# A change to a kernel

A Trainium2 kernel in Tile for eight cores. Each change is traced through the code before it is run; then its result is given, and at the end why.

## The inputs

From the reference program:

~~~python
D_MODEL = 1024
BATCH = 1
SEQ = 1024
DEPTH = 2
N_META = 16
D_CONV = 512
CONV_A_WIDTH = 3
DN_HEADS = 4
DN_HEAD_DIM = 128
DN_DIM = DN_HEADS * DN_HEAD_DIM
DN_CONV_WIDTH = 4
DN_CHUNK = 64
D_MIX = D_CONV + DN_DIM
IN_DIM = 3 * D_CONV + 4 * DN_DIM + 2 * DN_HEADS
SWA_HEADS = 16
SWA_KV_HEADS = 4
SWA_HEAD_DIM = 64
SWA_WINDOW = 128
SWA_BLOCK = 128
D_FF = 2816
FFN_CONV_WIDTH = 3
EPS = 1e-6
N_EVEN = (DEPTH + 1) // 2
N_ODD = DEPTH // 2
kernel_name = "hybrid_shortconv_gdn_swa_convffn_meta"
_drawn_inputs = setup_float32
def setup_float32(seed: int = 0) -> dict:
    key = jax.random.key(0)
    ks = jax.random.split(key, 24)
    nrm = lambda k, s, scale: jax.random.normal(k, s, jnp.float32) * scale
    gain = lambda k, s: 1.0 + 0.05 * jax.random.normal(k, s, jnp.float32)
    dt = jnp.exp(jax.random.uniform(ks[7], (N_EVEN, DN_HEADS), jnp.float32, np.log(1e-3), np.log(1e-1)))
    return {
        "x": nrm(ks[0], (BATCH, SEQ, D_MODEL), 1.0),
        "meta_tokens": nrm(ks[1], (N_META, D_MODEL), 1.0),
        "attn_norm_w": gain(ks[2], (DEPTH, D_MODEL)),
        "ffn_norm_w": gain(ks[3], (DEPTH, D_MODEL)),
        "mix_w_in": nrm(ks[4], (N_EVEN, D_MODEL, IN_DIM), D_MODEL ** -0.5),
        "conv_a_w": nrm(ks[5], (N_EVEN, CONV_A_WIDTH, D_CONV), CONV_A_WIDTH ** -0.5),
        "dn_conv_w": nrm(ks[6], (N_EVEN, DN_CONV_WIDTH, 3 * DN_DIM), DN_CONV_WIDTH ** -0.5),
        "dn_a_log": jnp.log(jax.random.uniform(ks[8], (N_EVEN, DN_HEADS), jnp.float32, 1.0, 16.0)),
        "dn_dt_bias": dt + jnp.log(-jnp.expm1(-dt)),
        "dn_norm_w": gain(ks[9], (N_EVEN, DN_HEAD_DIM)),
        "mix_w_out": nrm(ks[10], (N_EVEN, D_MIX, D_MODEL), D_MIX ** -0.5),
        "swa_wq": nrm(ks[11], (N_ODD, D_MODEL, SWA_HEADS * SWA_HEAD_DIM), D_MODEL ** -0.5),
        "swa_wk": nrm(ks[12], (N_ODD, D_MODEL, SWA_KV_HEADS * SWA_HEAD_DIM), D_MODEL ** -0.5),
        "swa_wv": nrm(ks[13], (N_ODD, D_MODEL, SWA_KV_HEADS * SWA_HEAD_DIM), D_MODEL ** -0.5),
        "swa_q_norm_w": gain(ks[14], (N_ODD, SWA_HEAD_DIM)),
        "swa_k_norm_w": gain(ks[15], (N_ODD, SWA_HEAD_DIM)),
        "swa_sinks": nrm(ks[16], (N_ODD, SWA_HEADS), 0.5),
        "swa_wo": nrm(ks[17], (N_ODD, SWA_HEADS * SWA_HEAD_DIM, D_MODEL), (SWA_HEADS * SWA_HEAD_DIM) ** -0.5),
        "ffn_w_up": nrm(ks[18], (DEPTH, D_MODEL, 2 * D_FF), D_MODEL ** -0.5),
        "ffn_conv_w": nrm(ks[19], (DEPTH, FFN_CONV_WIDTH, D_FF), FFN_CONV_WIDTH ** -0.5),
        "ffn_w_down": nrm(ks[20], (DEPTH, D_FF, D_MODEL), D_FF ** -0.5),
    }
def setup_float32(seed=0):
    import zlib
    import numpy as np
    out = dict(_drawn_inputs(seed))
    spreads = {}
    factors = {'swa_q_norm_w': 8.0, 'swa_k_norm_w': 8.0, 'swa_sinks': 8.0}
    for name, (base, spread) in spreads.items():
        noise = np.random.default_rng([zlib.crc32(name.encode()), seed]).standard_normal(out[name].shape)
        drawn = base * np.exp(spread * noise) if base else spread * noise
        out[name] = __import__('jax').numpy.asarray(drawn.astype(out[name].dtype))
    for name, factor in factors.items():
        out[name] = (out[name] * factor).astype(out[name].dtype)
    return out
def setup_inputs():
    return {k: jnp.asarray(v).astype(jnp.bfloat16) for k, v in setup_float32(0).items()}
~~~

## The kernel

This version passes the check below. Parts that the changes do not touch are left out, as marked.

~~~python
import numpy as np
import ml_dtypes
from concourse import mybir, bass
from concourse.libnrt import PhysicalAddress, get_dma_mask_from_physical, logical_to_physical_core_id
from concourse.kernels.custom_comms.operand import DstId, remote_transfer
BF = mybir.dt.bfloat16
F16 = mybir.dt.float16
F32 = mybir.dt.float32
AF = mybir.ActivationFunctionType
OP = mybir.AluOpType
GROUPS = [list(range(8))]
EPS = 1e-6
T = 520
C = 104
NCH = 5
HALO0 = 10
W0 = T + HALO0
HF = 8
EXT = 144
KW = 247
CAXES = ("core_b", "hbm")
NEG = -1e30
def input_shard_spec():
    return {
        "conv_a_w": (None, None, CAXES),
# ... lines 26 to 35 left out
    }
def _tables():
    bf = ml_dtypes.bfloat16
    ident = np.eye(128, dtype=bf)
# ... lines 40 to 68 left out
    sm = np.zeros((8, 128, 2), dtype=np.float32)
    sm[4:, :, 0] = 1.0
    sm[:4, :, 1] = 1.0
    return consts, triu, am, sm.reshape(8 * 128, 2)
def _send(tc, cc, sem, plan):
    for arm in tc.SwitchCoreId([mybir.EngineType.Pool], n=512):
        base = arm.logical - arm.logical % 8
        me = arm.logical % 8
        taken = 0
        trs = []
        todo = plan(me)
        order = sorted(range(len(todo)), key=lambda q: (todo[q][0] // 4 == me // 4))
        for q in order:
            dr, ne, src, dst = todo[q]
            pd = logical_to_physical_core_id((base + dr) % 128, arm.node_id_4 & 1, trn_type="TRN2")
            free = get_dma_mask_from_physical(arm.pa.phys, pd) & ~taken
            es = [e for e in range(16) if free >> e & 1][:ne]
            assert len(es) == ne, (me, dr, hex(free))
            m = sum(1 << e for e in es)
            taken |= m
            pa = PhysicalAddress.from_phys(pd)
            trs.append(remote_transfer(dst_ids=[DstId(rid=pa.rid, pnc=pa.pnc)], dma_engine_mask=m,
                                       remote_sem=sem.sem, src=src, dst=dst))
        if trs:
            cc.remote_dma_fused(trs)
def kernel(tc, ins, outs):
    nc = tc.nc
    consts_np, triu_np, am_np, sm_np = _tables()
    d_const = nc.inline_tensor(consts_np, name="k_const")
    d_triu = nc.inline_tensor(triu_np.reshape(128, -1), name="k_triu")
# ... lines 99 to 101 left out
    cc_ = pid % 4
    ss_ = pid // 4
    with tc.sbuf_pool(name="sb", bufs=1) as sb, tc.psum_pool(name="pp", bufs=1) as pp:
        stack = [sb]
        opened = {}
        def push(name):
            cm_ = tc.sbuf_pool(name=name, bufs=1, reuse_waits="tile")
            opened[name] = cm_
            stack.append(cm_.__enter__())
        def pop(name):
            stack.pop()
            opened[name].__exit__(None, None, None)
        def st(name, shape, dt=F16, **kw):
            return stack[-1].tile(shape, dt, name=name, **kw)
        def P2(name="p2"):
            return pp.tile([128, 2, 512], F32, name=name, tag="p2", bufs=3)
        def P1(name="p1", dt=F32):
            return pp.tile([128, 512 if dt == F32 else 1024], dt, name=name, tag="p1", bufs=2)
# ... lines 120 to 135 left out
        res = st("res", [128, 2, T], F32)
        id16 = st("id16", [128, 128])
        con = st("con", [128, 3 * 128 + 9 * C], BF)
        tri = st("tri", [128, 2, C], F32)
        sm = st("sm", [128, 2], F32)
        NR = 70
        pr = st("pr", [NR, 128], BF)
        prm = st("prm", [128, NR], F32)
        gsc = st("gsc", [C, 2], BF)
        snk = st("snk", [C, 4], BF)
        wout = st("wout", [128, 4, 2, 256], BF)
        wup = [st("wup0", [128, 8, 2, 704], BF), None]
        wdn = [st("wdn0", [128, 6, 4, 256], BF), None]
        onesF = st("onesF", [4, 128], F32)
        nc.gpsimd.memset(onesF[:], 1.0)
        eps4 = st("eps4", [128, 1], F32)
        nc.gpsimd.memset(eps4[:], 4 * EPS)
        push("pA0")
        hnT = st("hnT", [128, 8, W0])
        win = st("win", [128, 8, 7, 128], BF)
        wba = st("wba", [128, 8, 2], BF)
        dgc = st("dgc", [128, 15, 128], BF)
        xr = st("xr", [106, 5, 256], BF)
        push("pA1")
        x = ins["x"][0]
        meta = ins["meta_tokens"]
        dma = nc.sync.dma_start
        xt = st("xt", [106, 5, 1024], BF)
        fA = st("fA", [26, 1024], BF)
        fB = st("fB", [26, 1024], BF)
        nc.vector.memset(fA[:], 0.0)
        dma(out=xt[:, 1:5, :], in_=x[bass.ds(ss_ * 520 + 80, 424), :].rearrange("(t p) d -> p t d", p=106))
        dma(out=fA[10:26, :], in_=meta[:, :])
        dma(out=fB[:], in_=x[494:520, :])
        dma(out=xt[26:106, 0, :], in_=x[bass.ds(ss_ * 520, 80), :])
        dma(out=sm[:], in_=d_sm[bass.ds(pid * 128, 128), :])
        dma(out=con[:], in_=d_const[:, :])
        ident = con[:, 0:128]
        blk = con[:, 128:256]
        ones = con[:, 256:384]
        cm = con[:, 384:].rearrange("p (n c) -> p n c", n=9)
        dma(out=tri[:].rearrange("p a b -> p (a b)"), in_=d_triu[:, :])
        nc.gpsimd.memset(pr[:], 0.0)
        dma(out=pr[0:8, :], in_=ins["attn_norm_w"][0].rearrange("(k p) -> k p", p=128))
        dma(out=pr[8:10, :], in_=ins["ffn_norm_w"][0, bass.ds(cc_ * 256, 256)].rearrange("(k p) -> k p", p=128))
        dma(out=pr[10:12, :], in_=ins["attn_norm_w"][1, bass.ds(cc_ * 256, 256)].rearrange("(k p) -> k p", p=128))
        dma(out=pr[12:14, :], in_=ins["ffn_norm_w"][1, bass.ds(cc_ * 256, 256)].rearrange("(k p) -> k p", p=128))
        dma(out=pr[14:17, :], in_=ins["conv_a_w"][0])
        for g in range(3):
            dma(out=pr[17 + 4 * g:21 + 4 * g, :], in_=ins["dn_conv_w"][0][:, bass.ds(cc_ * 128 + 512 * g, 128)])
        dma(out=pr[29:30, :], in_=ins["dn_norm_w"][:, :])
        dma(out=pr[30:31, 0:64], in_=ins["swa_q_norm_w"][:, :])
        dma(out=pr[30:31, 64:128], in_=ins["swa_q_norm_w"][:, :])
        dma(out=pr[31:32, 0:64], in_=ins["swa_k_norm_w"][:, :])
        dma(out=pr[31:32, 64:128], in_=ins["swa_k_norm_w"][:, :])
        for l in range(2):
            for tp in range(3):
                r0 = 32 + 18 * l + 6 * tp
                dma(out=pr[r0:r0 + 5, :], in_=ins["ffn_conv_w"][l, tp, 0:640].rearrange("(k p) -> k p", p=128))
                dma(out=pr[r0 + 5:r0 + 6, 0:64], in_=ins["ffn_conv_w"][l, tp:tp + 1, 640:704])
        dma(out=gsc[:, 0:1], in_=ins["dn_a_log"][0:1, :].broadcast_to([C, 1]))
        dma(out=gsc[:, 1:2], in_=ins["dn_dt_bias"][0:1, :].broadcast_to([C, 1]))
        dma(out=snk[:], in_=ins["swa_sinks"][0:1, :].broadcast_to([C, 4]))
        wi = ins["mix_w_in"][0]
        wiv = wi[:, 0:3584].rearrange("(k p) (g f) -> p k g f", p=128, g=7)
        for g in (4, 3, 5, 0, 2, 1, 6):
            dma(out=win[:, :, g, :], in_=wiv[:, :, g, bass.ds(cc_ * 128, 128)])
        wbv = wi[:, 3584:3592].rearrange("(k p) (g f) -> p k g f", p=128, g=2)
        dma(out=wba[:, :, 0:1], in_=wbv[:, :, 0, bass.ds(cc_, 1)])
        dma(out=wba[:, :, 1:2], in_=wbv[:, :, 1, bass.ds(cc_, 1)])
        wov = ins["mix_w_out"][0].rearrange("(i c p) d -> p c i d", p=128, i=2)
        for i in range(2):
            dma(out=wout[:, :, i, :], in_=wov[:, :, i, :])
        def load_ffn(l):
            v = ins["ffn_w_up"][l].rearrange("(k p) (g f) -> p k g f", p=128, g=2)
            for k in range(8):
                dma(out=wup[l][:, k], in_=v[:, k, :, bass.ds(cc_ * 704, 704)])
            for q in range(4):
                col = ((pid + (1 + q)) % 4) * 256
                dma(out=wdn[l][:, 0:5, q, :],
                    in_=ins["ffn_w_down"][l, 0:640, bass.ds(col, 256)].rearrange("(k p) d -> p k d", p=128))
                dma(out=wdn[l][0:64, 5, q, :], in_=ins["ffn_w_down"][l, 640:704, bass.ds(col, 256)])
        load_ffn(0)
        with tc.collective(
            replica_groups=GROUPS,
            shared_outs=[rS[:], rBig[:], rR1[:]] + [t[:] for t in hx[:2] + hq + he + heq],
            sems=12,
        ) as cc:
            sems = list(cc.sems)
            def ag(src, dst_of, n_eng=4):
                return lambda r: [(4 * (r // 4) + j, n_eng, src, dst_of(r % 4)) for j in range(4)]
            V, A, PE, G = nc.vector, nc.scalar, nc.tensor, nc.gpsimd
            def rsq(o, i, **kw):
                A.activation(o, i, AF.Ln, **kw)
                A.activation(o, o, AF.Exp, scale=-0.5)
            V.tensor_scalar(out=fB[:], in0=fB[:], scalar1=sm[0:26, 0:1], scalar2=None, op0=OP.mult)
            V.scalar_tensor_tensor(out=xt[0:26, 0, :], in0=fA[:], scalar=sm[0:26, 1:2], in1=fB[:], op0=OP.mult, op1=OP.add)
            V.tensor_copy(id16[:], ident)
            ptp = P1("ptp", BF)
            PE.transpose(ptp[:, 0:NR], pr[:], ident[0:NR, 0:NR])
            V.tensor_copy(prm[:], ptp[:, 0:NR])
            V.tensor_scalar(out=prm[:, 30:31], in0=prm[:, 30:31], scalar1=0.125, scalar2=None, op0=OP.mult)
            ssq0 = st("ssq0", [106, 5], F32)
            junk = st("junk", [128, 1024])
            junk2 = st("junk2", [128, 1024])
            for t in (1, 2, 3, 4, 0):
                if t in (1, 3, 0):
                    A.activation(junk[0:106, :], xt[:, t, :], AF.Square, accum_out=ssq0[:, t:t + 1])
                else:
                    V.scalar_tensor_tensor(out=junk2[0:106, :], in0=xt[:, t, :], scalar=1.0, in1=xt[:, t, :],
                                           op0=OP.mult, op1=OP.mult, accum_out=ssq0[:, t:t + 1])
            rs0 = st("rs0", [106, 5], F32)
            V.tensor_scalar(out=rs0[:], in0=ssq0[:], scalar1=1.0 / 1024, scalar2=EPS, op0=OP.mult, op1=OP.add)
            rsq(rs0[:], rs0[:])
            xn = st("xn", [106, 5, 1024])
            for t in range(5):
                V.tensor_scalar(out=xn[:, t, :], in0=xt[:, t, :], scalar1=rs0[:, t:t + 1], scalar2=None, op0=OP.mult)
            for k in range(8):
                p = P1("pt", F16)
                for t in range(5):
                    PE.transpose(p[:, 106 * t:106 * t + 106], xn[:, t, 128 * k:128 * k + 128], id16[0:106, 0:106])
                if k % 2:
                    V.tensor_scalar(out=hnT[:, k, :], in0=p[:, 0:W0], scalar1=prm[:, k:k + 1], scalar2=None, op0=OP.mult)
                else:
                    A.activation(hnT[:, k, :], p[:, 0:W0], AF.Copy, scale=prm[:, k:k + 1])
            dma(out=xr[:], in_=xt[:, :, bass.ds(cc_ * 256, 256)])
            pop("pA1")
            push("pA2")
            def proj(g):
                p = P2(f"pj{g}")
                for hf in range(2):
                    for k in range(8):
                        PE.matmul(p[:, hf, 0:265], lhsT=win[:, k, g, :], rhs=hnT[:, k, 265 * hf:265 * hf + 265],
                                  start=(k == 0), stop=(k == 7))
                return p
            for q in range(15):
                col = 17 + q if q < 12 else 14 + (q - 12)
                G.tensor_scalar(out=dgc[:, q, :], in0=ident, scalar1=prm[:, col:col + 1], scalar2=None, op0=OP.mult)
            def conv(src, q0, taps):
                p = P2("pcv")
                for hf in range(2):
                    for tp in range(taps):
                        o = HALO0 - (taps - 1) + tp + 260 * hf
                        PE.matmul(p[:, hf, 0:260], lhsT=dgc[:, q0 + tp, :], rhs=src[:, o:o + 260],
                                  start=(tp == 0), stop=(tp == taps - 1))
                return p
            def v2(ap):
                return ap.rearrange("p (a b) -> p a b", a=2)
            def silu2(p, name, dt=F16):
                th = st(name + "_th", [128, T], F32, tag="th", bufs=2)
                A.activation(v2(th[:]), p[:, :, 0:260], AF.Tanh, scale=0.5)
                y = st(name, [128, T], dt)
                V.scalar_tensor_tensor(out=v2(y[:]), in0=v2(th[:]), scalar=1.0, in1=p[:, :, 0:260], op0=OP.add, op1=OP.mult)
                return y
            pba = P1("pba")
            for n in range(NCH):
                for k in range(8):
                    PE.matmul(pba[0:C, 2 * n:2 * n + 2], lhsT=hnT[:, k, HALO0 + C * n:HALO0 + C * n + C], rhs=wba[:, k, :],
                              start=(k == 0), stop=(k == 7))
            ba = pba[0:C, 0:10].rearrange("p (n a) -> p n a", a=2)
# ... lines 296 to 316 left out
            SL = [(n // 3, n % 3) for n in range(NCH)]
            BK = [(0, 0, 3), (1, 3, 2)]
            def slot(p, n, w=C, rows=128):
                b, q = SL[n]
                return p[0:rows, b, w * q:w * q + w]
            def bank(p, b, cnt, w=C, rows=128):
                return p[0:rows, b, 0:w * cnt].rearrange("p (n c) -> p n c", n=cnt)
            pdr = P2("pdr")
# ... lines 325 to 335 left out
            V.tensor_tensor(out=kdl, in0=dr[0:C, :, C - 1], in1=dcol, op=OP.subtract)
            A.activation(kdl, kdl, AF.Exp)
            edr = st("edr", [128, NCH, C], F32)
            A.activation(edr[:], dr[:], AF.Exp)
            DT = st("DT", [C, NCH, C], F32)
            V.tensor_tensor(out=DT[:], in0=dr[0:C], in1=dcol.unsqueeze(2).broadcast_to([C, NCH, C]), op=OP.subtract)
            V.tensor_scalar(out=DT[:], in0=DT[:], scalar1=0.0, scalar2=None, op0=OP.min)
            A.activation(DT[:], DT[:], AF.Exp)
            DTi = st("DTi", [C, NCH, C])
            V.tensor_tensor(out=DTi[:], in0=DT[:], in1=cm[0:C, 0:1, :].broadcast_to([C, NCH, C]), op=OP.mult)
            Wm = st("Wm", [C, NCH, C])
            V.tensor_tensor(out=Wm[:], in0=DTi[:], in1=cm[0:C, 1:2, :].broadcast_to([C, NCH, C]), op=OP.mult)
            for b, f, cnt in BK:
                V.tensor_tensor(out=Wm[:, f:f + cnt], in0=Wm[:, f:f + cnt], in1=bank(pbr, b, cnt, rows=C), op=OP.mult)
            def qk_path(g, q0, name, scl):
                p = proj(g)
                pb = st(name + "_p", [128, W0], tag="cvp", bufs=2)
                A.activation(v2(pb[:]), p[:, :, 0:265], AF.Copy)
                y = silu2(conv(pb, q0, 4), name + "_s")
                if scl is None:
                    return y
                sq = st(name + "_sq", [128, T], BF, tag="sqn", bufs=2)
                V.tensor_tensor(out=sq[:], in0=y[:], in1=y[:], op=OP.mult)
                pn = P2("pn")
                for hf in range(2):
                    PE.matmul(pn[:, hf, 0:260], lhsT=ones, rhs=sq[:, 260 * hf:260 * hf + 260], start=True, stop=True)
                rn = st(name + "_rn", [128, T], F32, tag="rnn", bufs=2)
                rsq(v2(rn[:]), pn[:, :, 0:260], bias=eps4[:])
                o = st(name, [128, NCH, C])
                V.scalar_tensor_tensor(out=o[:].rearrange("p a b -> p (a b)"), in0=y[:], scalar=scl, in1=rn[:],
                                       op0=OP.mult, op1=OP.mult)
                return o
            kT = qk_path(4, 4, "kT", 1.0)
            pkk = P2("pkk")
            for n in range(NCH):
                PE.matmul(slot(pkk, n, rows=C), lhsT=kT[:, n, :], rhs=kT[:, n, :], start=True, stop=True)
            AT = st("AT", [C, NCH, C])
            for b, f, cnt in BK:
                V.tensor_tensor(out=AT[:, f:f + cnt], in0=bank(pkk, b, cnt, rows=C), in1=Wm[:, f:f + cnt], op=OP.mult)
            ATm = st("ATm", [C, 7, NCH, C])
            for q in range(7):
                e = V if q < 2 else G
                e.tensor_tensor(out=ATm[:, q], in0=AT[:], in1=cm[0:C, 2 + q:3 + q, :].broadcast_to([C, NCH, C]), op=OP.mult)
            idb = ident[0:C, 0:C].unsqueeze(1)
            Y = st("Y0", [C, NCH, C], tag="invY", bufs=2)
            V.tensor_tensor(out=Y[:], in0=idb.broadcast_to([C, NCH, C]), in1=ATm[:, 0], op=OP.subtract)
            X = st("X0", [C, NCH, C], tag="invX", bufs=2)
            ptx = P1("ptx", F16)
            for n in range(NCH):
                PE.transpose(ptx[0:C, C * n:C * n + C], Y[:, n, :], id16[0:C, 0:C])
            V.tensor_copy(X[:].rearrange("p a b -> p (a b)"), ptx[0:C, 0:T])
            qT = qk_path(3, 0, "qT", 128 ** -0.5)
            vT = qk_path(5, 8, "vT", None)
            for q in range(1, 7):
                pP = P2("pP")
                R = st(f"R{q}", [C, NCH, C], tag="invR", bufs=2)
# ... lines 392 to 402 left out
                if q < 6:
# ... lines 404 to 409 left out
                    X = Xn
                Y = Yn
# ... lines 412 to 427 left out
            QK = st("QK", [C, NCH, C])
# ... lines 429 to 438 left out
            MT = st("MT", [128, NCH, 128])
# ... lines 440 to 445 left out
            SP = st("SP", [128, NCH + 1, 256])
# ... lines 447 to 463 left out
            cc.wait_inc(sems[0], 8, acquire=[rS[:]])
            gi = st("gi", [128, W0])
            pg = proj(0)
            A.activation(v2(gi[:]), pg[:, :, 0:265], AF.Copy)
            pg = proj(2)
            gh = st("gh", [128, W0])
            V.tensor_tensor(out=v2(gh[:]), in0=v2(gi[:]), in1=pg[:, :, 0:265], op=OP.mult)
            pca = conv(gh, 12, 3)
            ca = st("ca", [128, T])
            A.activation(v2(ca[:]), pca[:, :, 0:260], AF.Copy)
            def proj_main(g):
                p = P2(f"pj{g}")
                for hf in range(2):
                    for k in range(8):
                        PE.matmul(p[:, hf, 0:260], lhsT=win[:, k, g, :], rhs=hnT[:, k, HALO0 + 260 * hf:HALO0 + 260 * hf + 260],
                                  start=(k == 0), stop=(k == 7))
                return p
            pg = proj_main(1)
            ya = st("ya", [128, T], BF)
            V.tensor_tensor(out=v2(ya[:]), in0=v2(ca[:]), in1=pg[:, :, 0:260], op=OP.mult)
            _send(tc, cc, sems[1], ag(ya[:], lambda c: rYa[:, c]))
            cc.wait_inc(sems[1], 16, acquire=[rYa])
            pz = proj_main(6)
            z2 = silu2(pz, "z2")
            hw = st("hw", [128, 1], F32)
            V.tensor_scalar(out=hw[:], in0=prm[:, 29:30], scalar1=0.5, scalar2=None, op0=OP.mult)
            V.tensor_scalar(out=z2[:], in0=z2[:], scalar1=hw[:], scalar2=None, op0=OP.mult)
            for i in range(2):
                p = P1("prs", BF)
                for t in range(5):
                    PE.transpose(p[:, 106 * t:106 * t + 106], xr[:, t, 128 * i:128 * i + 128], ident[0:106, 0:106])
                A.activation(res[:, i, :], p[:, HALO0:W0], AF.Copy)
            pG = P2("pG")
            for n in range(NCH):
                PE.matmul(slot(pG, n), lhsT=uw[:, n, 128:256], rhs=QK[:, n, :], start=True, stop=True)
            GT = st("GT", [128, NCH, C])
            for b, f, cnt in BK:
                V.tensor_tensor(out=GT[:, f:f + cnt], in0=qd[:, f:f + cnt], in1=bank(pG, b, cnt), op=OP.subtract)
            pR = P2("pR")
            for n in range(NCH):
                PE.matmul(slot(pR, n), lhsT=SP[:, n, 128:256], rhs=GT[:, n, :], start=True, stop=True)
            RT = st("RT", [128, NCH, C])
            for b, f, cnt in BK:
                A.activation(RT[:, f:f + cnt], bank(pR, b, cnt), AF.Copy)
            sA = st("sA", [128, 128])
            V.tensor_scalar(out=sA[:], in0=rS[:], scalar1=sm[:, 0:1], scalar2=None, op0=OP.mult)
            pO = P2("pO")
            for n in range(NCH):
# ... lines 512 to 515 left out
            osq = st("osq", [128, NCH, C], BF)
            for b, f, cnt in BK:
                A.activation(osq[:, f:f + cnt], bank(pO, b, cnt), AF.Square)
            pn = P2("pno")
            for n in range(NCH):
                PE.matmul(slot(pn, n), lhsT=ones, rhs=osq[:, n, :], start=True, stop=True)
            orn = st("orn", [128, NCH, C], F32)
            yb = st("yb", [128, NCH, C])
            z3 = z2[:].rearrange("p (n c) -> p n c", n=NCH)
            for b, f, cnt in BK:
                V.tensor_scalar(out=orn[:, f:f + cnt], in0=bank(pn, b, cnt), scalar1=1.0 / 128, scalar2=EPS, op0=OP.mult, op1=OP.add)
                rsq(orn[:, f:f + cnt], orn[:, f:f + cnt])
                V.tensor_tensor(out=orn[:, f:f + cnt], in0=orn[:, f:f + cnt], in1=z3[:, f:f + cnt], op=OP.mult)
                V.tensor_tensor(out=yb[:, f:f + cnt], in0=orn[:, f:f + cnt], in1=bank(pO, b, cnt), op=OP.mult)
            _send(tc, cc, sems[2], ag(yb[:].rearrange("p a b -> p (a b)"), lambda c: rYb[:, c]))
            cc.wait_inc(sems[2], 16, acquire=[rYb])
            pop("pA2")
            pop("pA0")
            push("pB")
            wq = st("wq", [128, 8, 256], BF)
            dma(out=wq[:], in_=ins["swa_wq"][0].rearrange("(k p) f -> p k f", p=128))
            wkk = st("wkk", [128, 8, 128], BF)
            dma(out=wkk[:, :, 0:64], in_=ins["swa_wk"][0].rearrange("(k p) f -> p k f", p=128))
            dma(out=wkk[:, :, 64:128], in_=ins["swa_wk"][0].rearrange("(k p) f -> p k f", p=128))
            wv = st("wv", [128, 8, 64], BF)
            dma(out=wv[:], in_=ins["swa_wv"][0].rearrange("(k p) f -> p k f", p=128))
            amt = st("amt", [C, NCH, KW], BF)
            dma(out=amt[:].rearrange("p a b -> p (a b)"), in_=d_am[bass.ds(pid * C, C), :])
            wo = st("wo", [128, 4, 2, 256], BF)
            dma(out=wo[:].rearrange("p c i d -> p (c i) d"), in_=ins["swa_wo"][0].rearrange("(k p) d -> p k d", p=128))
            wup[1] = st("wup1", [128, 8, 2, 704], BF)
            wdn[1] = st("wdn1", [128, 6, 4, 256], BF)
            load_ffn(1)
            def out_proj(wt, rhs_of, order):
                ps = []
                for m in range(2):
                    p = P2(f"po{m}")
                    for hf in range(2):
                        for q, (i, c) in enumerate(order):
                            PE.matmul(p[:, hf, 0:260], lhsT=wt[:, c, i, 128 * m:128 * m + 128], rhs=rhs_of(i, c, hf),
                                      start=(q == 0), stop=(q == len(order) - 1))
                    ps.append(p)
                return ps
            hq_tiles = {}
            def residual_and_gather(idx, ps, wcol, sem_m, sem_e, last=False):
# ... lines 561 to 585 left out
                if n == HF:
                    V.tensor_copy(rowe[:], row[:, T - HF:T])
                else:
                    V.tensor_copy(rowe[:, 0:16], row[:, 0:16])
                    V.tensor_copy(rowe[:, 16:n], row[:, T - 128:T])
                def planr(r):
                    return [(4 * (r // 4) + j, 4, row[:], hq[idx][r % 4:r % 4 + 1, :]) for j in range(4)]
                def plane(r):
                    if r >= 4:
                        return []
                    return [(j, 2, ex_[:], he[idx][:, r]) for j in range(8)]
                def planq(r):
                    if r >= 4:
                        return []
                    return [(j, 2, rowe[:], heq[idx][r:r + 1, :]) for j in range(8)]
# ... lines 601 to 603 left out
                cc.wait_inc(sem_e, 32, acquire=[hq[idx][:], he[idx][:], heq[idx][:]])
                pb_ = P2("pbc")
                onesf = onesF
                for hf in range(2):
                    PE.matmul(pb_[:, hf, 0:260], lhsT=onesf[0:4, :], rhs=hq[idx][:, 260 * hf:260 * hf + 260], start=True, stop=True)
                PE.matmul(pb_[:, 0, 260:260 + n], lhsT=onesf[0:4, :], rhs=heq[idx][:], start=True, stop=True)
                rbc = st(f"rbc{idx}", [128, n + T], F32, tag="rbc")
                V.tensor_scalar(out=v2(rbc[:, n:]), in0=pb_[:, :, 0:260], scalar1=1.0 / 1024, scalar2=EPS, op0=OP.mult, op1=OP.add)
                V.tensor_scalar(out=rbc[:, 0:n], in0=pb_[:, 0, 260:260 + n], scalar1=1.0 / 1024, scalar2=EPS, op0=OP.mult, op1=OP.add)
                rsq(rbc[:], rbc[:])
                return rbc
            def ffn(l, idx, rbc, sem):
                H, E = hx[idx], he[idx]
                wu, wd = wup[l], wdn[l]
                cw = 32 + 18 * l
                V.tensor_scalar(out=rbc[:, 0:HF], in0=rbc[:, 0:HF], scalar1=sm[:, 0:1], scalar2=None, op0=OP.mult)
                push(f"pF{l}")
                act = st(f"act{l}", [128, 6, T], tag="act")
                KT = [(c, i) for c in range(4) for i in range(2)]
                def up(lhs_of, halo, M=128):
                    p = P2("pup")
                    for hf in range(2):
                        for q, (c, i) in enumerate(KT):
                            PE.matmul(p[0:M, hf, 0:260], lhsT=lhs_of(q), rhs=H[:, c, i, 260 * hf:260 * hf + 260],
                                      start=(q == 0), stop=(q == 7))
                    if halo:
                        for q, (c, i) in enumerate(KT):
                            PE.matmul(p[0:M, 0, 260:260 + HF], lhsT=lhs_of(q), rhs=E[:, c, i, :], start=(q == 0), stop=(q == 7))
                    return p
                for m in range(6):
                    M = 128 if m < 5 else 64
                    f0 = 128 * m
                    pg_ = up(lambda q: wu[:, q, 0, f0:f0 + M], True, M)
                    gs = st("gs", [128, HF + T], tag="gs", bufs=2)
                    V.tensor_tensor(out=gs[0:M, 0:HF], in0=pg_[0:M, 0, 260:260 + HF], in1=rbc[0:M, 0:HF], op=OP.mult)
                    V.tensor_tensor(out=v2(gs[0:M, HF:]), in0=pg_[0:M, :, 0:260], in1=v2(rbc[0:M, HF:]), op=OP.mult)
                    cv = st("cv", [128, T], F32, tag="cv", bufs=2)
# ... lines 641 to 653 left out
                for j in range(4):
                    for m in range(2):
                        p = P2("pdn")
                        for hf in range(2):
                            for k in range(6):
                                K = 128 if k < 5 else 64
# ... lines 660 to 669 left out
                    if j < 3:
                        def planj(r, j=j):
                            return [(4 * (r // 4) + (r % 4 + 1 + j) % 4, 16, pt[:, j], rR[l][:, j])]
                        _send(tc, cc, sem, planj)
# ... lines 674 to 681 left out
            ps = out_proj(wout, lambda i, c, hf: rY[i][:, c, 260 * hf:260 * hf + 260], [(i, c) for i in range(2) for c in range(4)])
            rbc = residual_and_gather(0, ps, 8, sems[3], sems[4])
            ps = ffn(0, 0, rbc, sems[5])
            rbc = residual_and_gather(1, ps, 10, sems[6], sems[7])
            H, E = hx[1], he[1]
            push("pAt")
            KT = [(c, i) for c in range(4) for i in range(2)]
            def qkv(lhs_of, M, ext):
                p = P2("pqkv")
                for hf in range(2):
                    for q, (c, i) in enumerate(KT):
                        PE.matmul(p[0:M, hf, 0:260], lhsT=lhs_of(q), rhs=H[:, c, i, 260 * hf:260 * hf + 260], start=(q == 0), stop=(q == 7))
                if ext:
                    for q, (c, i) in enumerate(KT):
                        PE.matmul(p[0:M, 0, 260:260 + EXT], lhsT=lhs_of(q), rhs=E[:, c, i, :], start=(q == 0), stop=(q == 7))
                return p
            def head_norm(src, n, wcol, scl, name):
                sq = st(name + "sq", [128, n], BF)
                G.tensor_tensor(out=sq[:], in0=src, in1=src, op=OP.mult)
                p = P2("phn")
                half = n // 2
                for hf in range(2):
                    PE.matmul(p[:, hf, 0:half], lhsT=blk, rhs=sq[:, half * hf:half * hf + half], start=True, stop=True)
                rn = st(name + "rn", [128, n], F32)
                V.tensor_scalar(out=v2(rn[:]), in0=p[:, :, 0:half], scalar1=1.0 / 64, scalar2=EPS, op0=OP.mult, op1=OP.add)
                rsq(rn[:], rn[:])
                o = st(name, [128, n])
                V.scalar_tensor_tensor(out=o[:], in0=src, scalar=prm[:, wcol:wcol + 1], in1=rn[:], op0=OP.mult, op1=OP.mult)
                return o
            pk = qkv(lambda q: wkk[:, q, :], 128, True)
            k1 = st("k1", [128, EXT + T])
            V.tensor_tensor(out=k1[:, 0:EXT], in0=pk[:, 0, 260:260 + EXT], in1=rbc[:, 0:EXT], op=OP.mult)
            V.tensor_tensor(out=v2(k1[:, EXT:]), in0=pk[:, :, 0:260], in1=v2(rbc[:, EXT:]), op=OP.mult)
            kn = head_norm(k1[:], EXT + T, 31, 1.0, "kn")
            kw = st("kw", [128, NCH, KW])
            for t in range(NCH):
                G.tensor_copy(kw[:, t, 0:231], kn[:, 17 + C * t:17 + C * t + 231])
                G.tensor_copy(kw[:, t, 231:KW], kn[:, 0:16])
            qn = []
            for m in range(2):
                pq_ = qkv(lambda q: wq[:, q, 128 * m:128 * m + 128], 128, False)
                q1 = st(f"q1{m}", [128, T])
                V.tensor_tensor(out=v2(q1[:]), in0=pq_[:, :, 0:260], in1=v2(rbc[:, EXT:]), op=OP.mult)
                qn.append(head_norm(q1[:], T, 30, 0.125, f"qn{m}"))
            pv_ = qkv(lambda q: wv[:, q, :], 64, True)
            v1 = st("v1", [64, EXT + T])
            V.tensor_tensor(out=v1[:, 0:EXT], in0=pv_[0:64, 0, 260:260 + EXT], in1=rbc[0:64, 0:EXT], op=OP.mult)
            V.tensor_tensor(out=v2(v1[:, EXT:]), in0=pv_[0:64, :, 0:260], in1=v2(rbc[0:64, EXT:]), op=OP.mult)
            vw = st("vw", [64, NCH, KW])
            vt = st("vt", [128, NCH, 2, 64])
# ... lines 732 to 810 left out
~~~

## The check

Each version is built for the chip and then run in the instruction-level simulator with its race detector on. The run must end, and the outputs must be finite and agree with the reference within bounds. A version can fail by a data race, a semaphore race, a deadlock, NaN or inf, wrong values, a read of memory that it has not written, or a refusal by the build. The simulator fills memory that was never written with NaN and refuses most reads of bytes that still belong to an earlier tile. Tile gives a tile its slot at its first write; tiles of one tag take their slots in the order in which the code first writes them, while other ready work may be reordered; a deadlock over slots is found when the kernel is built. The race detector takes semaphore waits and drains, with what follows from them, as order. Queue order serves between TensorE's matmuls and transposes, except in the row-tile case below; on another engine it does not order a compute instruction's write after an earlier compute instruction's read, whatever the distance. It also counts as data races, when nothing orders them, two engines on one PSUM bank and 32-partition quadrant, reads included; two matmuls from different row tiles of one tiling mode into one bank and quadrant; and two Pool instructions in which different Q7 cores both read or both write the same 16 partitions, the cores being counted from each operand's start partition. A wait on an engine's compute instruction covers its earlier compute instructions. Most reads of SBUF or PSUM bytes last written under another tensor's name are refused, padding included.

## Change 1, to the kernel above

~~~diff
--- before.py
+++ after.py
@@ -140,6 +140,8 @@
         sm = st("sm", [128, 2], F32)
         NR = 70
         pr = st("pr", [NR, 128], BF)
+        pr2 = st("pr2", [NR, 128], BF)
+        nc.gpsimd.memset(pr2[:], 0.0)
         prm = st("prm", [128, NR], F32)
         gsc = st("gsc", [C, 2], BF)
         snk = st("snk", [C, 4], BF)
@@ -148,14 +150,20 @@
         wdn = [st("wdn0", [128, 6, 4, 256], BF), None]
         onesF = st("onesF", [4, 128], F32)
         nc.gpsimd.memset(onesF[:], 1.0)
-        eps4 = st("eps4", [128, 1], F32)
-        nc.gpsimd.memset(eps4[:], 4 * EPS)
+        mhalf = st("mhalf", [128, 1], F32)
+        nc.gpsimd.memset(mhalf[:], -0.5)
+        epc = st("epc", [128, 2], F32)
+        nc.gpsimd.memset(epc[:, 0:1], EPS)
+        nc.gpsimd.memset(epc[:, 1:2], 4 * EPS)
         push("pA0")
         hnT = st("hnT", [128, 8, W0])
         win = st("win", [128, 8, 7, 128], BF)
         wba = st("wba", [128, 8, 2], BF)
         dgc = st("dgc", [128, 15, 128], BF)
         xr = st("xr", [106, 5, 256], BF)
+        fAr = st("fAr", [26, 256], BF)
+        fBr = st("fBr", [26, 256], BF)
+        nc.gpsimd.memset(fAr[:], 0.0)
         push("pA1")
         x = ins["x"][0]
         meta = ins["meta_tokens"]
@@ -164,45 +172,58 @@
         fA = st("fA", [26, 1024], BF)
         fB = st("fB", [26, 1024], BF)
         nc.vector.memset(fA[:], 0.0)
-        dma(out=xt[:, 1:5, :], in_=x[bass.ds(ss_ * 520 + 80, 424), :].rearrange("(t p) d -> p t d", p=106))
-        dma(out=fA[10:26, :], in_=meta[:, :])
-        dma(out=fB[:], in_=x[494:520, :])
+        xc = bass.ds(cc_ * 256, 256)
+        dma(out=xt[:, 1, :], in_=x[bass.ds(ss_ * 520 + 80, 106), :])
+        dma(out=xt[:, 2, :], in_=x[bass.ds(ss_ * 520 + 186, 106), :])
+        nc.scalar.dma_start(out=con[:], in_=d_const[:, :])
+        dma(out=xt[:, 3, :], in_=x[bass.ds(ss_ * 520 + 292, 106), :])
+        nc.gpsimd.memset(pr[:], 0.0)
+        nc.scalar.dma_start(out=pr[0:8, :], in_=ins["attn_norm_w"][0].rearrange("(k p) -> k p", p=128))
+        dma(out=xt[:, 4, :], in_=x[bass.ds(ss_ * 520 + 398, 106), :])
+        nc.scalar.dma_start(out=fB[:], in_=x[494:520, :])
+        nc.scalar.dma_start(out=fA[10:26, :], in_=meta[:, :])
         dma(out=xt[26:106, 0, :], in_=x[bass.ds(ss_ * 520, 80), :])
         dma(out=sm[:], in_=d_sm[bass.ds(pid * 128, 128), :])
-        dma(out=con[:], in_=d_const[:, :])
+        wi = ins["mix_w_in"][0]
+        wiv = wi[:, 0:3584].rearrange("(k p) (g f) -> p k g f", p=128, g=7)
+        def load_win(g):
+            dma(out=win[:, :, g, :], in_=wiv[:, :, g, bass.ds(cc_ * 128, 128)])
+        load_win(4)
+        dma(out=pr[17:29, :],
+            in_=ins["dn_conv_w"][0].rearrange("t (g f) -> g t f", g=3)[:, :, bass.ds(cc_ * 128, 128)])
+        load_win(3)
+        load_win(5)
+        wbv = wi[:, 3584:3592].rearrange("(k p) (g f) -> p k g f", p=128, g=2)
+        dma(out=wba[:, :, 0:1], in_=wbv[:, :, 0, bass.ds(cc_, 1)])
+        dma(out=wba[:, :, 1:2], in_=wbv[:, :, 1, bass.ds(cc_, 1)])
+        nc.scalar.dma_start(out=tri[:].rearrange("p a b -> p (a b)"), in_=d_triu[:, :])
         ident = con[:, 0:128]
         blk = con[:, 128:256]
         ones = con[:, 256:384]
         cm = con[:, 384:].rearrange("p (n c) -> p n c", n=9)
-        dma(out=tri[:].rearrange("p a b -> p (a b)"), in_=d_triu[:, :])
-        nc.gpsimd.memset(pr[:], 0.0)
-        dma(out=pr[0:8, :], in_=ins["attn_norm_w"][0].rearrange("(k p) -> k p", p=128))
-        dma(out=pr[8:10, :], in_=ins["ffn_norm_w"][0, bass.ds(cc_ * 256, 256)].rearrange("(k p) -> k p", p=128))
-        dma(out=pr[10:12, :], in_=ins["attn_norm_w"][1, bass.ds(cc_ * 256, 256)].rearrange("(k p) -> k p", p=128))
-        dma(out=pr[12:14, :], in_=ins["ffn_norm_w"][1, bass.ds(cc_ * 256, 256)].rearrange("(k p) -> k p", p=128))
-        dma(out=pr[14:17, :], in_=ins["conv_a_w"][0])
-        for g in range(3):
-            dma(out=pr[17 + 4 * g:21 + 4 * g, :], in_=ins["dn_conv_w"][0][:, bass.ds(cc_ * 128 + 512 * g, 128)])
-        dma(out=pr[29:30, :], in_=ins["dn_norm_w"][:, :])
-        dma(out=pr[30:31, 0:64], in_=ins["swa_q_norm_w"][:, :])
-        dma(out=pr[30:31, 64:128], in_=ins["swa_q_norm_w"][:, :])
-        dma(out=pr[31:32, 0:64], in_=ins["swa_k_norm_w"][:, :])
-        dma(out=pr[31:32, 64:128], in_=ins["swa_k_norm_w"][:, :])
+        nc.scalar.dma_start(out=gsc[:, 0:1], in_=ins["dn_a_log"][0:1, :].broadcast_to([C, 1]))
+        nc.scalar.dma_start(out=gsc[:, 1:2], in_=ins["dn_dt_bias"][0:1, :].broadcast_to([C, 1]))
+        nc.scalar.dma_start(out=pr[14:17, :], in_=ins["conv_a_w"][0])
+        nc.scalar.dma_start(out=pr[29:30, :], in_=ins["dn_norm_w"][:, :])
+        for g in (0, 2, 1, 6):
+            load_win(g)
+        dma(out=pr2[8:10, :], in_=ins["ffn_norm_w"][0, bass.ds(cc_ * 256, 256)].rearrange("(k p) -> k p", p=128))
+        dma(out=pr2[10:12, :], in_=ins["attn_norm_w"][1, bass.ds(cc_ * 256, 256)].rearrange("(k p) -> k p", p=128))
+        dma(out=pr2[12:14, :], in_=ins["ffn_norm_w"][1, bass.ds(cc_ * 256, 256)].rearrange("(k p) -> k p", p=128))
+        dma(out=xr[:, 1:5, :], in_=x[bass.ds(ss_ * 520 + 80, 424), xc].rearrange("(t p) d -> p t d", p=106))
+        dma(out=xr[26:106, 0, :], in_=x[bass.ds(ss_ * 520, 80), xc])
+        dma(out=fBr[:], in_=x[494:520, xc])
+        dma(out=fAr[10:26, :], in_=meta[:, xc])
+        sd = nc.scalar.dma_start
+        for q in range(2):
+            sd(out=pr2[30:31, 64 * q:64 * q + 64], in_=ins["swa_q_norm_w"][:, :])
+            sd(out=pr2[31:32, 64 * q:64 * q + 64], in_=ins["swa_k_norm_w"][:, :])
         for l in range(2):
             for tp in range(3):
                 r0 = 32 + 18 * l + 6 * tp
-                dma(out=pr[r0:r0 + 5, :], in_=ins["ffn_conv_w"][l, tp, 0:640].rearrange("(k p) -> k p", p=128))
-                dma(out=pr[r0 + 5:r0 + 6, 0:64], in_=ins["ffn_conv_w"][l, tp:tp + 1, 640:704])
-        dma(out=gsc[:, 0:1], in_=ins["dn_a_log"][0:1, :].broadcast_to([C, 1]))
-        dma(out=gsc[:, 1:2], in_=ins["dn_dt_bias"][0:1, :].broadcast_to([C, 1]))
-        dma(out=snk[:], in_=ins["swa_sinks"][0:1, :].broadcast_to([C, 4]))
-        wi = ins["mix_w_in"][0]
-        wiv = wi[:, 0:3584].rearrange("(k p) (g f) -> p k g f", p=128, g=7)
-        for g in (4, 3, 5, 0, 2, 1, 6):
-            dma(out=win[:, :, g, :], in_=wiv[:, :, g, bass.ds(cc_ * 128, 128)])
-        wbv = wi[:, 3584:3592].rearrange("(k p) (g f) -> p k g f", p=128, g=2)
-        dma(out=wba[:, :, 0:1], in_=wbv[:, :, 0, bass.ds(cc_, 1)])
-        dma(out=wba[:, :, 1:2], in_=wbv[:, :, 1, bass.ds(cc_, 1)])
+                sd(out=pr2[r0:r0 + 5, :], in_=ins["ffn_conv_w"][l, tp, 0:640].rearrange("(k p) -> k p", p=128))
+                sd(out=pr2[r0 + 5:r0 + 6, 0:64], in_=ins["ffn_conv_w"][l, tp:tp + 1, 640:704])
+        sd(out=snk[:], in_=ins["swa_sinks"][0:1, :].broadcast_to([C, 4]))
         wov = ins["mix_w_out"][0].rearrange("(i c p) d -> p c i d", p=128, i=2)
         for i in range(2):
             dma(out=wout[:, :, i, :], in_=wov[:, :, i, :])
@@ -225,40 +246,31 @@
             def ag(src, dst_of, n_eng=4):
                 return lambda r: [(4 * (r // 4) + j, n_eng, src, dst_of(r % 4)) for j in range(4)]
             V, A, PE, G = nc.vector, nc.scalar, nc.tensor, nc.gpsimd
-            def rsq(o, i, **kw):
-                A.activation(o, i, AF.Ln, **kw)
-                A.activation(o, o, AF.Exp, scale=-0.5)
+            def rsq(o, i, scale, eps):
+                e = {EPS: 0, 4 * EPS: 1}[eps]
+                A.activation(o, i, AF.Sqrt, scale=scale, bias=epc[0:o.shape[0], e:e + 1])
+                V.reciprocal(o, o)
             V.tensor_scalar(out=fB[:], in0=fB[:], scalar1=sm[0:26, 0:1], scalar2=None, op0=OP.mult)
             V.scalar_tensor_tensor(out=xt[0:26, 0, :], in0=fA[:], scalar=sm[0:26, 1:2], in1=fB[:], op0=OP.mult, op1=OP.add)
             V.tensor_copy(id16[:], ident)
             ptp = P1("ptp", BF)
-            PE.transpose(ptp[:, 0:NR], pr[:], ident[0:NR, 0:NR])
-            V.tensor_copy(prm[:], ptp[:, 0:NR])
-            V.tensor_scalar(out=prm[:, 30:31], in0=prm[:, 30:31], scalar1=0.125, scalar2=None, op0=OP.mult)
+            PE.transpose(ptp[:, 0:8], pr[0:8, :], ident[0:8, 0:8])
+            V.tensor_copy(prm[:, 0:8], ptp[:, 0:8])
             ssq0 = st("ssq0", [106, 5], F32)
             junk = st("junk", [128, 1024])
-            junk2 = st("junk2", [128, 1024])
+            rs0 = st("rs0", [106, 5], F32)
+            xn = st("xn", [106, 5, 1024])
             for t in (1, 2, 3, 4, 0):
-                if t in (1, 3, 0):
-                    A.activation(junk[0:106, :], xt[:, t, :], AF.Square, accum_out=ssq0[:, t:t + 1])
-                else:
-                    V.scalar_tensor_tensor(out=junk2[0:106, :], in0=xt[:, t, :], scalar=1.0, in1=xt[:, t, :],
-                                           op0=OP.mult, op1=OP.mult, accum_out=ssq0[:, t:t + 1])
-            rs0 = st("rs0", [106, 5], F32)
-            V.tensor_scalar(out=rs0[:], in0=ssq0[:], scalar1=1.0 / 1024, scalar2=EPS, op0=OP.mult, op1=OP.add)
-            rsq(rs0[:], rs0[:])
-            xn = st("xn", [106, 5, 1024])
-            for t in range(5):
+                A.activation(junk[0:106, :], xt[:, t, :], AF.Square, accum_out=ssq0[:, t:t + 1])
+                V.tensor_scalar(out=rs0[:, t:t + 1], in0=ssq0[:, t:t + 1], scalar1=1.0 / 1024, scalar2=EPS, op0=OP.mult, op1=OP.add)
+                G.tensor_tensor(out=rs0[:, t:t + 1], in0=rs0[:, t:t + 1], in1=mhalf[0:106, :], op=OP.pow)
                 V.tensor_scalar(out=xn[:, t, :], in0=xt[:, t, :], scalar1=rs0[:, t:t + 1], scalar2=None, op0=OP.mult)
-            for k in range(8):
                 p = P1("pt", F16)
-                for t in range(5):
-                    PE.transpose(p[:, 106 * t:106 * t + 106], xn[:, t, 128 * k:128 * k + 128], id16[0:106, 0:106])
-                if k % 2:
-                    V.tensor_scalar(out=hnT[:, k, :], in0=p[:, 0:W0], scalar1=prm[:, k:k + 1], scalar2=None, op0=OP.mult)
-                else:
-                    A.activation(hnT[:, k, :], p[:, 0:W0], AF.Copy, scale=prm[:, k:k + 1])
-            dma(out=xr[:], in_=xt[:, :, bass.ds(cc_ * 256, 256)])
+                for k in range(8):
+                    PE.transpose(p[:, 106 * k:106 * k + 106], xn[:, t, 128 * k:128 * k + 128], id16[0:106, 0:106])
+                p3 = p[:, 0:848].rearrange("p (k t) -> p k t", k=8)
+                V.tensor_tensor(out=hnT[:, :, 106 * t:106 * t + 106], in0=p3,
+                                in1=prm[:, 0:8].unsqueeze(2).broadcast_to([128, 8, 106]), op=OP.mult)
             pop("pA1")
             push("pA2")
             def proj(g):
@@ -268,6 +280,9 @@
                         PE.matmul(p[:, hf, 0:265], lhsT=win[:, k, g, :], rhs=hnT[:, k, 265 * hf:265 * hf + 265],
                                   start=(k == 0), stop=(k == 7))
                 return p
+            ptp = P1("ptp1", BF)
+            PE.transpose(ptp[:, 0:30], pr[0:30, :], ident[0:30, 0:30])
+            V.tensor_copy(prm[:, 14:30], ptp[:, 14:30])
             for q in range(15):
                 col = 17 + q if q < 12 else 14 + (q - 12)
                 G.tensor_scalar(out=dgc[:, q, :], in0=ident, scalar1=prm[:, col:col + 1], scalar2=None, op0=OP.mult)
@@ -360,7 +375,7 @@
                 for hf in range(2):
                     PE.matmul(pn[:, hf, 0:260], lhsT=ones, rhs=sq[:, 260 * hf:260 * hf + 260], start=True, stop=True)
                 rn = st(name + "_rn", [128, T], F32, tag="rnn", bufs=2)
-                rsq(v2(rn[:]), pn[:, :, 0:260], bias=eps4[:])
+                rsq(v2(rn[:]), pn[:, :, 0:260], 1.0, 4 * EPS)
                 o = st(name, [128, NCH, C])
                 V.scalar_tensor_tensor(out=o[:].rearrange("p a b -> p (a b)"), in0=y[:], scalar=scl, in1=rn[:],
                                        op0=OP.mult, op1=OP.mult)
@@ -488,6 +503,13 @@
             hw = st("hw", [128, 1], F32)
             V.tensor_scalar(out=hw[:], in0=prm[:, 29:30], scalar1=0.5, scalar2=None, op0=OP.mult)
             V.tensor_scalar(out=z2[:], in0=z2[:], scalar1=hw[:], scalar2=None, op0=OP.mult)
+            ptp = P1("ptp2", BF)
+            PE.transpose(ptp[:, 0:NR], pr2[:], ident[0:NR, 0:NR])
+            V.tensor_copy(prm[:, 8:14], ptp[:, 8:14])
+            V.tensor_copy(prm[:, 30:NR], ptp[:, 30:NR])
+            V.tensor_scalar(out=prm[:, 30:31], in0=prm[:, 30:31], scalar1=0.125, scalar2=None, op0=OP.mult)
+            V.tensor_scalar(out=fBr[:], in0=fBr[:], scalar1=sm[0:26, 0:1], scalar2=None, op0=OP.mult)
+            V.scalar_tensor_tensor(out=xr[0:26, 0, :], in0=fAr[:], scalar=sm[0:26, 1:2], in1=fBr[:], op0=OP.mult, op1=OP.add)
             for i in range(2):
                 p = P1("prs", BF)
                 for t in range(5):
@@ -523,8 +545,7 @@
             yb = st("yb", [128, NCH, C])
             z3 = z2[:].rearrange("p (n c) -> p n c", n=NCH)
             for b, f, cnt in BK:
-                V.tensor_scalar(out=orn[:, f:f + cnt], in0=bank(pn, b, cnt), scalar1=1.0 / 128, scalar2=EPS, op0=OP.mult, op1=OP.add)
-                rsq(orn[:, f:f + cnt], orn[:, f:f + cnt])
+                rsq(orn[:, f:f + cnt], bank(pn, b, cnt), 1.0 / 128, EPS)
                 V.tensor_tensor(out=orn[:, f:f + cnt], in0=orn[:, f:f + cnt], in1=z3[:, f:f + cnt], op=OP.mult)
                 V.tensor_tensor(out=yb[:, f:f + cnt], in0=orn[:, f:f + cnt], in1=bank(pO, b, cnt), op=OP.mult)
             _send(tc, cc, sems[2], ag(yb[:].rearrange("p a b -> p (a b)"), lambda c: rYb[:, c]))
@@ -608,9 +629,8 @@
                     PE.matmul(pb_[:, hf, 0:260], lhsT=onesf[0:4, :], rhs=hq[idx][:, 260 * hf:260 * hf + 260], start=True, stop=True)
                 PE.matmul(pb_[:, 0, 260:260 + n], lhsT=onesf[0:4, :], rhs=heq[idx][:], start=True, stop=True)
                 rbc = st(f"rbc{idx}", [128, n + T], F32, tag="rbc")
-                V.tensor_scalar(out=v2(rbc[:, n:]), in0=pb_[:, :, 0:260], scalar1=1.0 / 1024, scalar2=EPS, op0=OP.mult, op1=OP.add)
-                V.tensor_scalar(out=rbc[:, 0:n], in0=pb_[:, 0, 260:260 + n], scalar1=1.0 / 1024, scalar2=EPS, op0=OP.mult, op1=OP.add)
-                rsq(rbc[:], rbc[:])
+                rsq(rbc[:, 0:n], pb_[:, 0, 260:260 + n], 1.0 / 1024, EPS)
+                rsq(v2(rbc[:, n:]), pb_[:, :, 0:260], 1.0 / 1024, EPS)
                 return rbc
             def ffn(l, idx, rbc, sem):
                 H, E = hx[idx], he[idx]
@@ -703,8 +723,7 @@
                 for hf in range(2):
                     PE.matmul(p[:, hf, 0:half], lhsT=blk, rhs=sq[:, half * hf:half * hf + half], start=True, stop=True)
                 rn = st(name + "rn", [128, n], F32)
-                V.tensor_scalar(out=v2(rn[:]), in0=p[:, :, 0:half], scalar1=1.0 / 64, scalar2=EPS, op0=OP.mult, op1=OP.add)
-                rsq(rn[:], rn[:])
+                rsq(v2(rn[:]), p[:, :, 0:half], 1.0 / 64, EPS)
                 o = st(name, [128, n])
                 V.scalar_tensor_tensor(out=o[:], in0=src, scalar=prm[:, wcol:wcol + 1], in1=rn[:], op0=OP.mult, op1=OP.mult)
                 return o
~~~

### Trace

1. The diff in order.
 - Persistent tiles: adds `pr2` [70,128] BF, zeroed by Pool; `eps4` becomes `mhalf` [128,1] and `epc` [128,2] F32.
 - pA0: adds `fAr` and `fBr` [26,256] BF, with `fAr` zeroed.
 - Loads: reordered over sync and scalar; `xt` arrives in separate DMAs; `pr` keeps rows 0:8 and 14:30, and `pr2` takes 8:14 and 30:68; `dn_conv_w` becomes one DMA; `xr`, `fBr`, `fAr` come from DRAM.
 - `rsq`: Ln/Exp becomes ScalarE Sqrt plus `V.reciprocal`.
 - First norm: runs per tile t, with Pool `pow`, eight transposes into one p1 tile and one multiply into `hnT`; `junk2` and the `xt` to `xr` DMA go.
 - pA2: adds `ptp1` (prm 14:30), later `ptp2` (prm 8:14 and 30:70) and the completion of `xr`.
 - Four `rsq` users are rewritten: `rn` of `qk_path`, `orn`, `rbc`, `head_norm`.

2. Is every `pr` byte written before it is read? `nc.gpsimd.memset(pr[:], 0.0)` stands in the code before the DMA into `pr[0:8, :]`, so Tile orders the overlapping writes that way. The first transpose reads `pr[0:8, :]`. The second reads `pr[0:30, :]`: 0:8 from `attn_norm_w`, 8:14 zero, 14:17 from `conv_a_w`, 17:29 from `dn_conv_w`, 29 from `dn_norm_w`. All are under the name `pr`, so no unwritten byte is involved.

3. Does the merged `dn_conv_w` load place rows as the old loop did? Old: g=0 to 17:21, g=1 to 21:25, g=2 to 25:29, columns `cc_*128 + 512*g`. New: `rearrange("t (g f) -> g t f", g=3)` with f=512, columns `cc_*128`. Row-major order over (g,t) puts (0,0) at 17, (1,2) at 17+6=23 and (2,3) at 28; column 512g + 128cc_ is the same. Each side has 12*128 elements. The destination is `pr[17:29, :]`, shape [12,128], while the source is [3,4,128]. The destination steps partitions in dim 0 only, and the DRAM side has three plain dims, so the hardware pattern is legal. Whether the builder wants equal shapes instead of equal counts is not shown in the printed lines, and the Trainium skill does not say. This remains a residual doubt, counted as H.

4. Who reads each `prm` column, and when? Columns 0:8 are copied from `ptp` before the t loop. `dgc` uses 17+q for q=0..11 (17 to 28) and 14 to 16 for q=12..14, after `prm[:, 14:30]` is copied. `hw` reads 29. `residual_and_gather` is handed 8 and 10, the FFN base is 32 + 18*l, and `head_norm` uses 30 and 31; all of these come after `ptp2`. The 0.125 factor on column 30 follows its copy. `pr2` is zeroed whole before its DMAs, so `pr2[:]` has no NaN row, including 64:128 of rows r0+5. Every printed reader finds its column filled.

5. Do the x tiles carry the old rows? Old tile t, row p was x row 520ss_ + 80 + 106(t-1) + p. New starts are 80, 186, 292, 398, which are 80 + 106(t-1). Tile 0 rows 26:106 are x rows 0:80 of the shard. Rows 0:26 are built from `fA` and `fB`; the `fA` memset precedes its scalar-queue DMA to rows 10:26. The different issuing queues rely on Tile's dependency tracking rather than on queue order. The contents are equal.

6. First-norm loop by hand, order (1,2,3,4,0). For t=1 ACT accumulates `ssq0[:, 1:2]`, Vector forms mean + EPS in `rs0[:, 1:2]`, Pool raises it to `mhalf[0:106, :]` = -0.5, and Vector scales `xn[:, 1, :]`. Is Pool legal here? All three operands are SBUF, F32, [106,1], and start at partition 0, so no PSUM is touched and each Q7 core stays on its own 16 partitions. The base is at least EPS even for zero halo rows, so the power is finite. The Trainium skill does not say whether Pool's `tensor_tensor` has `pow`; a refusal here is a second, small doubt.

7. Transposes in that loop: k=0 writes columns 0:106, k=4 424:530, k=7 742:848. The tile has 1024 F16 columns, one 2 KiB bank. Each start is 212k bytes, a multiple of 4, and the run of 106 is even, so the pair-writing rule for 2-byte transposes in the Trainium skill's PSUM page is satisfied. Those transposes never accumulate, so eight in one bank do no harm to each other. The multiply has one PSUM input, `p3`, and one SBUF broadcast; output `hnT[:, :, 106*t:106*t + 106]` ends at 530 = W0 for t=4. Tile 0 fills 0:106 last. Axis k of `p3` matches axis k of `prm[:, 0:8].unsqueeze(2)`.

8. Can the p1 slots deadlock? The tag has two. `ptp` is slot A, t=1 B, t=2 A after the `prm` copy, t=3 B, t=4 A, t=0 B; each reader is the multiply of its own trip. `ptp1` follows, freed by its copy, then `pba`. `ptp2` is written just before the two `prs` tiles and its two copies free it; it needs only `pr2` DMAs and `ident`. None waits for a later p1 tile. Transposing 30 and 70 columns gives even counts. The chain always moves on.

9. Is `xr` whole before `prs`? DMAs write `xr[:, 1:5, :]` and `xr[26:106, 0, :]`; Vector writes `xr[0:26, 0, :]` from `fAr` and scaled `fBr`. `fAr` rows 0:10 come from the Pool memset and 10:26 from meta. The column slice `xc` is cc_*256 to +256, the slice the removed DMA took. `xt` now has no reader after pA1 except its norm, and `xr`, `fAr`, `fBr` live in pA0, still open at that point. Rows 0:26 start at partition 0 on every operand. The residual is equal to the old one.

10. `rsq` values. Old: exp(-0.5 ln(v)). New: 1/sqrt(scale*x + eps), the affine form ScalarE applies before its function according to the Trainium skill. `qk_path` uses 1.0 and 4*EPS, matching `bias=eps4`. `orn` uses 1/128 and EPS, `rbc` 1/1024, `head_norm` 1/64. The dictionary lookup gets the same Python expressions, so keys match. `epc[0:o.shape[0], e:e + 1]` is [128,1] in each printed call. The arguments are sums of squares plus a positive number, so Sqrt stays real and the reciprocal finite.

11. Shapes in those calls: `v2(rbc[:, n:])` is [128,2,260] against `pb_[:, :, 0:260]`; `rbc[:, 0:n]` meets `pb_[:, 0, 260:260 + n]`, whose end 260+144=404 fits a bank. `v2(rn[:])` gives halves 332 for n=664 and 260 for 520. Together the two `rbc` calls cover n+T columns, so `ffn` reads no stale part.

12. Does moving PSUM reads from Vector to ACT make a bank conflict? In the `orn` loop ACT reads bank b of `pno` while Vector reads `pO`, a different live tile in different banks. In `rbc` both calls read on ACT. The only `pno` predecessor is TensorE, ordered by Tile. The reciprocal works on SBUF after ACT's write, a dependency Tile sees.

13. Dead names and space: printed uses of `eps4`, `junk2` and the old `rsq` signature are all replaced; left-out lines are not guessed at. Growth is 256 bytes for `pr2`, 512 each for `fAr` and `fBr` and a few bytes more, before padding; pA1 loses 2 KiB. The full total cannot be formed.

14. Semaphores: the printed `_send` and `wait_inc` pairs keep their counts; the diff removes none. The added scalar-queue DMAs use static addresses, and each register-based slice stays on sync.

15. Weighing: no race, unwritten read or wrong value follows from the printed lines. What remains is a build refusal, either from [12,128] against [3,4,128] or from Pool `pow`. The riskiest new access is `xr[0:26, 0, :]`, closed by the `scalar_tensor_tensor` that fills it before the `prs` transposes. The forecast is a pass.

Verdict before the run: it passes the check (chance of passing: 80 in 100).

### Result

The version passed the check.

## Why change 1 passed

A near version read memory that it had not written, or went out of bounds:

~~~text
concourse.bass_interp.WorkerFailure: Worker process crashed during simulation: 1 (exit code 1), 2 (exit code 1), 3 (exit code 1), 4 (exit code 1), 5 (exit code 1), 6 (exit code 1), 7 (exit code 1), 8 (exit code 1)
Worker 1 raised RuntimeError: Attempt to read data for sbuf tensor xt_148 (id: 41) accessed memory that's uninitialized
(The other workers' errors are in this exception's `raised`, and on stderr.)
~~~

From that version to this one:

~~~diff
--- before.py
+++ after.py
@@ -162,4 +162,7 @@
         dgc = st("dgc", [128, 15, 128], BF)
         xr = st("xr", [106, 5, 256], BF)
+        fAr = st("fAr", [26, 256], BF)
+        fBr = st("fBr", [26, 256], BF)
+        nc.gpsimd.memset(fAr[:], 0.0)
         push("pA1")
         x = ins["x"][0]
@@ -210,5 +213,6 @@
         dma(out=xr[:, 1:5, :], in_=x[bass.ds(ss_ * 520 + 80, 424), xc].rearrange("(t p) d -> p t d", p=106))
         dma(out=xr[26:106, 0, :], in_=x[bass.ds(ss_ * 520, 80), xc])
-        dma(out=xr[0:26, 0, :], in_=xt[0:26, 0, xc])
+        dma(out=fBr[:], in_=x[494:520, xc])
+        dma(out=fAr[10:26, :], in_=meta[:, xc])
         sd = nc.scalar.dma_start
         for q in range(2):
@@ -505,4 +509,6 @@
             V.tensor_copy(prm[:, 30:NR], ptp[:, 30:NR])
             V.tensor_scalar(out=prm[:, 30:31], in0=prm[:, 30:31], scalar1=0.125, scalar2=None, op0=OP.mult)
+            V.tensor_scalar(out=fBr[:], in0=fBr[:], scalar1=sm[0:26, 0:1], scalar2=None, op0=OP.mult)
+            V.scalar_tensor_tensor(out=xr[0:26, 0, :], in0=fAr[:], scalar=sm[0:26, 1:2], in1=fBr[:], op0=OP.mult, op1=OP.add)
             for i in range(2):
                 p = P1("prs", BF)
~~~

The place most easily broken is the residual copy `xr`, whose rows 0:26 of tile 0 depend on the core and are not one plain slice of `x`. The old kernel took `xr` from `xt` by a DMA placed after the `scalar_tensor_tensor` that fills `xt[0:26, 0, :]`, so those bytes were written. The change moves the `xr` loads up among the early loads.

In the near version the moved line was `dma(out=xr[0:26, 0, :], in_=xt[0:26, 0, xc])`, standing in the code before that `scalar_tensor_tensor`. Tile orders a read after the writes that precede it in the code, so nothing had filled those rows yet; the message, which prints worker 1's error, names sbuf tensor `xt_148` as uninitialized, and all eight workers crashed. That line is the only read of `xt` among the lines that differ.

The passing version drops it. `fBr` comes from `x[494:520, xc]`; `fAr` is zeroed whole, then rows 10:26 come from `meta[:, xc]`. Later `V.scalar_tensor_tensor(out=xr[0:26, 0, :], in0=fAr[:], ...)` writes the 26 rows before the `prs` transposes read them. The deciding rule, that a plain DMA may not read unwritten SBUF, comes from the check and the message.

On a chip. No chip run of this version is shown, and a pass in the simulator leaves that open.

The trace in hindsight. The forecast was right, and step 9 decided it: it names the writers of every row of `xr`, including rows 0:26 of tile 0, which the near version took from `xt` rows not yet written. Step 13's "pA1 loses 2 KiB" agrees with `junk2`, 1024 F16 elements. Step 14 holds: "each register-based slice stays on sync". `sd(out=snk[:], ...)` and the other scalar loads are static, and the `xr` source with `xc` is on sync. 

The pass settles two doubts for this build and simulator: the [12,128] against [3,4,128] load in step 3, and Pool `OP.pow` in step 6. Both had been left as guesses. Steps 10 and 13 covered printed calls only, with left-out users unseen.

To carry over. When a load or copy is moved earlier in a Tile kernel, check that each of its source rows, including ones a later compute instruction fills, is written before it in code order.
